# A change to a kernel

A Trainium2 kernel in Tile for eight cores. Each change is traced through the code before it is run; then its result is given, and at the end why.

## The inputs

From the reference program:

~~~python
D_MODEL = 1024
BATCH = 1
SEQ = 512
DEPTH = 1
CHUNK = 64
Q_BLOCK = 128
SB_HEADS = 8
SB_HEAD_DIM = 64
SB_WIDTH = SB_HEADS * SB_HEAD_DIM
CA_HEADS = 8
CA_HEAD_DIM = 64
CA_WIDTH = CA_HEADS * CA_HEAD_DIM
CA_LEFT_CHUNKS = 8
CA_BAND = (CA_LEFT_CHUNKS + 1) * CHUNK
REL_CLIP = 256
N_BRANCH = 2
PROJ_WIDTH = 3 * SB_WIDTH + 3 * CA_WIDTH
N_EXPERTS = 32
TOP_K = 4
D_EXPERT = D_MODEL
SWIGLU_ALPHA = 1.702
SWIGLU_LIMIT = 7.0
MOE_BLOCK = 128
RMS_EPS = 1e-6
N_MOD = 6
kernel_name = 'hybrid_stickbreak_chunkattn_moe_block'
_drawn_inputs = setup_float32
def setup_float32(seed: int = 0) -> dict:
    key = jax.random.key(0)
    ks = jax.random.split(key, 24)
    L, D, E, I = DEPTH, D_MODEL, N_EXPERTS, D_EXPERT
    nrm = lambda k, shape, s: jax.random.normal(k, shape, jnp.float32) * s
    return {
        'x': nrm(ks[0], (BATCH, SEQ, D), 1.0),
        'c': nrm(ks[1], (BATCH, D), 1.0),
        'w_ada': nrm(ks[2], (L, D, N_MOD * D), 0.25 * D ** -0.5),
        'b_ada': nrm(ks[3], (L, N_MOD * D), 0.02),
        'g_pre_mix': 1.0 + nrm(ks[4], (L, D), 0.05),
        'g_post_mix': 1.0 + nrm(ks[5], (L, D), 0.05),
        'w_in': nrm(ks[6], (L, D, PROJ_WIDTH), D ** -0.5),
        'rel_bias': nrm(ks[7], (L, CA_HEADS, 2 * REL_CLIP + 1), 0.5),
        'w_branch_sb': nrm(ks[8], (L, SB_WIDTH, D), SB_WIDTH ** -0.5),
        'w_branch_ca': nrm(ks[9], (L, CA_WIDTH, D), CA_WIDTH ** -0.5),
        'w_gate': nrm(ks[10], (L, D, N_BRANCH * D), D ** -0.5),
        'b_gate': nrm(ks[11], (L, N_BRANCH * D), 0.02),
        'w_out': nrm(ks[12], (L, D, D), D ** -0.5),
        'g_pre_ffn': 1.0 + nrm(ks[13], (L, D), 0.05),
        'g_post_ffn': 1.0 + nrm(ks[14], (L, D), 0.05),
        'w_router': nrm(ks[15], (L, D, E), D ** -0.5),
        'b_router': nrm(ks[16], (L, E), 0.01),
        'w_e1': nrm(ks[17], (L, E, D, 2 * I), D ** -0.5),
        'b_e1': nrm(ks[18], (L, E, 2 * I), 0.02),
        'w_e2': nrm(ks[19], (L, E, I, D), I ** -0.5),
        'b_e2': nrm(ks[20], (L, E, D), 0.02),
    }
def setup_float32(seed=0):
    import zlib
    import numpy as np
    out = dict(_drawn_inputs(seed))
    spreads = {}
    factors = {'b_gate': 8.0, 'g_post_ffn': 5.048, 'b_router': 3.111, 'b_e1': 8.0, 'b_e2': 8.0}
    for name, (base, spread) in spreads.items():
        noise = np.random.default_rng([zlib.crc32(name.encode()), seed]).standard_normal(out[name].shape)
        drawn = base * np.exp(spread * noise) if base else spread * noise
        out[name] = __import__('jax').numpy.asarray(drawn.astype(out[name].dtype))
    for name, factor in factors.items():
        out[name] = (out[name] * factor).astype(out[name].dtype)
    return out
def setup_inputs():
    return {k: jnp.asarray(v).astype(jnp.bfloat16) for k, v in setup_float32(0).items()}
~~~

## The kernel

This version passes the check below. Parts that the changes do not touch are left out, as marked.

~~~python
import math
from concourse import mybir, bass
F16, BF, F32, I32 = mybir.dt.float16, mybir.dt.bfloat16, mybir.dt.float32, mybir.dt.int32
ACT = mybir.ActivationFunctionType
OP = mybir.AluOpType
AX = mybir.AxisListType
ET = mybir.EngineType
A8 = ("core_a", "core_b", "hbm")
G8 = [list(range(8))]
NEG = -1.0e30
EPS = 1e-6
ALPHA = 1.702
LIM = 7.0
C = 256
CAP = 191
PK = 512
NS = 28
SLIM = ALPHA * LIM / (1.0 + math.exp(-ALPHA * LIM))
def input_shard_spec():
    return {
        "w_ada": (None, None, A8),
        "w_branch_sb": (None, None, A8),
        "w_branch_ca": (None, None, A8),
        "rel_bias": (None, A8, None),
        "w_e1": (None, A8, None, None),
        "b_e1": (None, A8, None),
        "w_e2": (None, A8, None, None),
        "b_e2": (None, A8, None),
    }
def dep(tc, a, b, sync=False, reason="order"):
    cls = mybir.DependencyClass.Sync if sync else mybir.DependencyClass.NoSync
    tc.add_manual_dep(a.ins, b.ins.name, mybir.DependencyInfo(cls, mybir.DependencyReason.DATA), reason=reason)
def kernel(tc, ins, outs):
# ... lines 34 to 36 left out
    mult, add = OP.mult, OP.add
    with tc.sbuf_pool(name="const", bufs=1) as cp, tc.sbuf_pool(name="big", bufs=1) as bp, \
            tc.sbuf_pool(name="keep", bufs=1) as kp, tc.psum_pool(name="ps", bufs=8) as pp:
        def bank(dt=F32, n=512, nm="bk"):
            return pp.tile([128, n], dt, name=nm, tag="bk")
        def slot(i, shape, dt, nm):
            return bp.tile(shape, dt, name=nm, tag=f"o{i}_{nm}", offset=4096 * i)
        def keep_warm(n, rhs, after=None):
            pw = bank(nm="warm")
            for _ in range(n):
                m_ = nc.tensor.matmul(pw[:], lhsT=rhs[:, 0:128], rhs=rhs, start=True, stop=True)
                if after is not None:
                    dep(tc, m_, after)
            return m_
# ... lines 51 to 53 left out
        cr = ep.tile([8, 128], BF, name="cr")
# ... lines 55 to 63 left out
        vr = ep.tile([90, 128], BF, name="vr")
# ... lines 65 to 69 left out
        for sl, part in enumerate([0, 3, 1, 4, 2, 5]):
            wins.append(nc.sync.dma_start(out=win[:, :, sl, :], in_=wv[:, :, bass.ds(pid * 64 + 512 * part, 64)]))
        rbrow = ep.tile([1, 640], BF, name="rbrow")
        nc.scalar.dma_start(out=rbrow[:, 0:384], in_=ins["rel_bias"][0, :, 129:513])
        nc.scalar.dma_start(out=vr[0:48, :], in_=rows(ins["b_ada"]))
        for i, nm in enumerate(["g_pre_mix", "g_post_mix", "g_pre_ffn", "g_post_ffn"]):
# ... lines 76 to 80 left out
        ve = ep.tile([96, 128], BF, name="ve")
        nc.sync.dma_start(out=ve[0:64, :], in_=ins["b_e1"][0].rearrange("e (k p) -> (e k) p", p=128))
        nc.sync.dma_start(out=ve[64:96, :], in_=ins["b_e2"][0].rearrange("e (k p) -> (e k) p", p=128))
        identf = cp.tile([128, 128], F32, name="identf")
# ... lines 85 to 87 left out
        identh = cp.tile([128, 128], F16, name="identh")
        identb = cp.tile([128, 128], BF, name="identb")
        nc.vector.tensor_copy(identb[:], identf[:])
        nc.vector.tensor_copy(identh[:], identf[:])
        mhalf = cp.tile([128, 4], F32, name="mhalf")
        nc.vector.memset(mhalf[:], -0.5)
        warm = cp.tile([128, 4], F32, name="warm")
        nc.scalar.activation(warm[:, 0:1], mhalf[:, 0:1], ACT.Softplus)
        ntri = cp.tile([128, 128], F16, name="ntri")
# ... lines 97 to 99 left out
        nones = cp.tile([128, 128], F16, name="nones")
        nc.vector.memset(nones[:], -1.0)
        cmask = cp.tile([128, 128], BF, name="cmask")
# ... lines 103 to 105 left out
        flipb = cp.tile([128, 128], BF, name="flipb")
# ... lines 107 to 109 left out
        ones_h = cp.tile([128, 64], F16, name="ones_h")
        nc.vector.memset(ones_h[:], 1.0)
        modT = kp.tile([128, 48], F32, name="modT")
        xo = kp.tile([128, 512], BF, name="xo")
        x1 = kp.tile([128, 512], F32, name="x1")
        gfrow = kp.tile([128, 512], F16, name="gfrow")
        bcol = kp.tile([128, 96], F32, name="bcol")
        H = kp.tile([128, 4, 1024], F16, name="H")
        wsel = kp.tile([128, 4, 4], F32, name="wsel")
        sil = [kp.tile([128, 2, C], BF, name=f"sil{i}") for i in range(2)]
        uu = [kp.tile([128, 2, C], BF, name=f"uu{i}") for i in range(2)]
        Yg = kp.tile([128, 8, PK + C], BF, name="Yg")
        Yt = kp.tile([128, 8, C], BF, name="Yt")
        wb = ep.tile([128, 8, 128], BF, name="wb")
# ... lines 124 to 128 left out
        wrt = ep.tile([128, 8, 32], BF, name="wrt")
        nc.sync.dma_start(out=wrt[:], in_=ins["w_router"][0].rearrange("(k p) n -> p k n", p=128))
        brt = ep.tile([1, 32], BF, name="brt")
# ... lines 132 to 141 left out
        cT = ep.tile([128, 8], BF, name="cT")
        nc.vector.tensor_copy(cT[:], pv[:, 0:8])
        mmine = ep.tile([128, 6], F32, name="mmine")
        mh = ep.tile([128, 6], F32, name="mh")
        def matvec(i):
            pm = bank()
            for j in range(6):
                for k in range(4 * i, 4 * i + 4):
                    nc.tensor.matmul(pm[:, j:j + 1], lhsT=wada[:, k, 128 * j:128 * j + 128], rhs=cT[:, k:k + 1],
                                     start=(k == 4 * i), stop=(k == 4 * i + 3))
            if i:
                dep(tc, wins[3], nc.vector.tensor_add(mmine[:], pm[:, 0:6], mh[:]), sync=True)
            else:
                nc.vector.tensor_copy(mh[:], pm[:, 0:6])
        matvec(0)
        ss = ep.tile([128, 4], F32, name="ss")
        rs = ep.tile([128, 4], F32, name="rs")
        junk = ep.tile([128, 1024], BF, name="junk")
        dg = ep.tile([128, 4, 128], F16, name="dg")
# ... lines 161 to 185 left out
        mall8 = ep.tile([128, 8, 6], F32, name="mall8")
# ... lines 187 to 191 left out
        vcol = ep.tile([128, 82], F32, name="vcol")
        nc.vector.tensor_copy(vcol[:], pv[:, 0:82])
        keep_warm(6, xnT[:, 0, :])
        gcol = ep.tile([128, 8], F32, name="gcol")
# ... lines 196 to 202 left out
        ext = nc.dram_tensor("rbext", [1, 640], BF)
# ... lines 204 to 206 left out
        tb = ep.tile([128, 512], BF, name="tb")
# ... lines 208 to 214 left out
        qT = ep.tile([128, 512], F16, name="qT")
        kT = ep.tile([128, 512], F16, name="kT")
        nc.scalar.mul(qT[:], pq[:], 0.125)
        kc = nc.vector.tensor_copy(kT[:], pk[:])
        dep(tc, nc.vector.memset(tb[0:64, 0:64], NEG), kc)
        def values(*cs):
            for c in cs:
                for k in range(8):
                    nc.tensor.matmul(pvv[:, 128 * c:128 * c + 128], lhsT=hT[:, k, 128 * c:128 * c + 128],
                                     rhs=win[:, k, 4:6, :], start=(k == 0), stop=(k == 7))
# ... lines 225 to 236 left out
        nmx = ep.tile([128, 4], F32, name="nmx")
        sm = ep.tile([128, 4], F32, name="sm")
        ds_ = ep.tile([128, 4, 128], F16, name="ds_")
# ... lines 240 to 249 left out
        v = ep.tile([128, 4, 128], F16, name="v")
# ... lines 251 to 267 left out
        oT = ep.tile([128, 512], F16, name="oT")
# ... lines 269 to 288 left out
        gt = ep.tile([128, 2, 512], F16, name="gt")
        hb = ep.tile([128, 2], F32, name="hb")
        nc.vector.tensor_scalar(hb[:], vcol[:, 80:82], 0.5, None, op0=mult)
        for g in range(2):
# ... lines 293 to 295 left out
            th = ep.tile([128, 512], F16, name="th", tag="th")
# ... lines 297 to 300 left out
        with tc.collective(replica_groups=G8, shared_outs=[oall[:]], sems=2) as cc:
# ... lines 302 to 304 left out
            for g in range(2):
                cc.wait_inc(cc.sems[g], inc, acquire=[oall[64 * g:64 * g + 64]])
        def piece(src):
            j = np_[0]
            np_[0] += 1
            t = slot(j % NS, [128, 8, 256], BF, f"w{j}")
            d = nc.sync.dma_start(out=t[:], in_=src)
            dep(tc, d, chain[-1])
            k = 2 if j < 16 else 3
            if len(chain) >= k:
                dep(tc, d, chain[-k], sync=True, reason="pace")
            chain.append(d)
            pieces.append(d)
            return t
        pieces = []
        W1, W2 = [], []
        def fetch(e):
            v1 = ins["w_e1"][0, bass.ds(e, 1)].rearrange("o (k p) n -> p (o k) n", p=128)
            v2 = ins["w_e2"][0, bass.ds(e, 1)].rearrange("o (k p) n -> p (o k) n", p=128)
            W1.append([[piece(v1[:, :, 1024 * g + 256 * q:1024 * g + 256 * q + 256]) for g in range(2)] for q in range(4)])
            W2.append([piece(v2[:, :, 256 * q:256 * q + 256]) for q in range(4)])
        for e in range(2):
            fetch(e)
        big256 = cp.tile([128, 2], F32, name="big256")
        nc.gpsimd.memset(big256[:, 0:1], 256.0)
        nc.gpsimd.memset(big256[:, 1:2], 384.0)
        ones_b = cp.tile([128, 128], BF, name="ones_b")
        dep(tc, nc.gpsimd.memset(ones_b[:], 1.0), kc)
        utri = cp.tile([128, 128], BF, name="utri")
        dep(tc, nc.gpsimd.memset(utri[:], 1.0), kc)
        nc.gpsimd.affine_select(out=utri[:], in_=utri[:], compare_op=OP.is_gt, fill=0.0, base=0,
                                pattern=[[1, 128]], channel_multiplier=-1)
        pairm = cp.tile([128, 128], F32, name="pairm")
        dep(tc, nc.gpsimd.tensor_add(pairm[:, 0:64], identf[:, 0:64], identf[:, 64:128]), kc)
        nc.gpsimd.tensor_copy(pairm[:, 64:128], pairm[:, 0:64])
        selm = cp.tile([128, 4, 64], BF, name="selm")
        dep(tc, nc.gpsimd.memset(selm[:], 0.0), kc)
        for R in range(8):
            nc.gpsimd.tensor_add(selm[:, 0, 0:16], selm[:, 0, 0:16], identb[:, 16 * R:16 * R + 16])
        for c in range(1, 4):
            nc.gpsimd.tensor_copy(selm[:, c, 16 * c:16 * c + 16], selm[:, 0, 0:16])
        iot = ep.tile([128, PK], I32, name="iot")
        dep(tc, nc.gpsimd.iota(iot[:], pattern=[[1, PK]], base=0, channel_multiplier=0), kc)
        ioth = cp.tile([128, PK], F16, name="ioth")
        nc.gpsimd.tensor_copy(ioth[:], iot[:])
        pv2 = bank(BF, 128)
        nc.tensor.transpose(pv2[:, 0:96], ve[:, :], identb[0:96, 0:96])
        nc.vector.tensor_copy(bcol[:], pv2[:, 0:96])
        nc.vector.tensor_scalar(bcol[:, 64:96], bcol[:, 64:96], ALPHA, None, op0=mult)
        for e in range(4):
            nc.vector.tensor_scalar(bcol[:, 16 * e:16 * e + 8], bcol[:, 16 * e:16 * e + 8], ALPHA, None, op0=mult)
            nc.vector.tensor_scalar(bcol[:, 16 * e + 8:16 * e + 16], bcol[:, 16 * e + 8:16 * e + 16], 1.0, None, op0=add)
        for t in uu + sil + [Yg, Yt]:
            dep(tc, nc.gpsimd.memset(t[:], 0.0), kc)
        py = [bank(nm="py"), bank(nm="py")]
        for g in range(2):
# ... lines 361 to 364 left out
        m1 = ep.tile([128, 2, 512], F16, name="m1")
        mT = ep.tile([128, 512], F16, name="mT")
# ... lines 367 to 369 left out
        vv = ep.tile([128, 4, 8], F32, name="vv")
        nc.vector.tensor_mul(vv[:, 0, :], modT[:, 16:24], vcol[:, 56:64])
        nc.vector.scalar_tensor_tensor(vv[:, 1, :], modT[:, 32:40], 1.0, vcol[:, 64:72], op0=add, op1=mult)
        nc.vector.tensor_copy(vv[:, 2, :], modT[:, 24:32])
        nc.vector.tensor_mul(vv[:, 3, :], modT[:, 40:48], vcol[:, 72:80])
        vrow = ep.tile([128, 3, 512], F16, name="vrow")
        vvh = ep.tile([128, 4, 8], F16, name="vvh")
        nc.vector.tensor_copy(vvh[:], vv[:])
        for i in range(4):
            pw = bank(nm="pw")
            for k in range(8):
                nc.tensor.matmul(pw[64 * (k // 4):64 * (k // 4) + 64, 128 * (k % 4):128 * (k % 4) + 128],
                                 lhsT=vvh[:, i, k:k + 1].to_broadcast([128, 64]), rhs=identh[:], start=True, stop=True)
            nc.scalar.copy(vrow[:, i, :] if i < 3 else gfrow[:], pw[:])
        mall = ep.tile([128, 8, 64], F16, name="mall")
        with tc.collective(replica_groups=G8, shared_outs=[mall[:]], sems=1) as cc:
# ... lines 386 to 394 left out
        def rstd(src, nm, meanwhile):
            s1 = ep.tile([128, 1], F32, name=nm + "a")
            nc.scalar.activation(junk[:, 0:512], src, ACT.Square, accum_out=s1[:])
            meanwhile()
            ps = bank(nm="prs")
            nc.tensor.matmul(ps[:, 0:1], lhsT=pairm[:], rhs=s1[:], start=True, stop=True)
            s2 = ep.tile([128, 1], F32, name=nm + "b")
            nc.vector.tensor_scalar(s2[:], ps[:, 0:1], 1.0 / 1024, EPS, op0=mult, op1=add)
            s3 = ep.tile([128, 1], F32, name=nm + "c")
            nc.gpsimd.tensor_tensor(s3[:], s2[:], mhalf[:, 0:1], op=OP.pow)
            return s3
        t1 = ep.tile([128, 512], F32, name="t1")
        r1 = rstd(px[:], "r1", lambda: nc.vector.tensor_mul(t1[:], px[:], vrow[:, 0, :]))
        nc.vector.scalar_tensor_tensor(x1[:], t1[:], r1[:], xo[:], op0=mult, op1=add)
        t2 = ep.tile([128, 512], F32, name="t2", tag="t1")
        r2 = rstd(x1[:], "r2", lambda: nc.vector.tensor_mul(t2[:], x1[:], vrow[:, 1, :]))
        h2h = ep.tile([128, 512], F16, name="h2h")
        hready = nc.vector.scalar_tensor_tensor(h2h[:], t2[:], r2[:], vrow[:, 2, :], op0=mult, op1=add)
        ph = bank(F16, nm="ph")
        for c in range(4):
            nc.tensor.transpose(ph[:, 128 * c:128 * c + 128], h2h[:, 128 * c:128 * c + 128], identh[:])
        h2T = ep.tile([128, 4, 128], F16, name="h2T")
        nc.scalar.copy(h2T[:].rearrange("p a b -> p (a b)"), ph[:])
        pl = bank(nm="pl")
        for k in range(8):
            nc.tensor.matmul(pl[0:64, 0:32], lhsT=h2T[:, k % 4, 64 * (k // 4):64 * (k // 4) + 64], rhs=wrt[:, k, :],
                             start=(k == 0), stop=False)
        nc.tensor.matmul(pl[0:64, 0:32], lhsT=ones_h[0:1, 0:64], rhs=brt[:], start=False, stop=True)
        lg = pl[0:64, 0:32]
        t8 = ep.tile([64, 8], F32, name="t8")
        nc.vector.max(t8[:], lg)
        nm = ep.tile([64, 1], F32, name="nm")
        nc.vector.tensor_scalar(nm[:], t8[:, 0:1], -1.0, None, op0=mult)
        el = ep.tile([64, 32], F32, name="el")
        nc.scalar.activation(el[:], lg, ACT.Exp, bias=nm[:])
        nc.scalar.activation(warm[0:64, 1:2], el[:, 0:1], ACT.Silu)
        wsum = ep.tile([64, 1], F32, name="wsum")
        wm = ep.tile([64, 32], F32, name="wm")
        nc.vector.scalar_tensor_tensor(wm[:], lg, t8[:, 3:4], el[:], op0=OP.is_ge, op1=mult, accum_out=wsum[:])
        nc.vector.reciprocal(wsum[:], wsum[:])
        wn = ep.tile([64, 32], F32, name="wn")
# ... lines 436 to 445 left out
        for j, d in milestones + [(13, wready)]:
            dep(tc, pieces[j], d, sync=True, reason="room for an exchange")
        ep_cm.__exit__(None, None, None)
        with tc.sbuf_pool(name="moe", bufs=1, reuse_waits="tile") as mp:
            Ps = [mp.tile([128, 4, C], BF, name=f"P{i}") for i in range(2)]
            PwT = mp.tile([128, 4, 512], BF, name="PwT")
            HI = mp.tile([128, 8, C], BF, name="hid")
            xs = [mp.tile([128, 8, C], BF, name=f"xs{i}") for i in range(2)]
            msk = mp.tile([128, 4, 4], BF, name="msk")
# ... lines 455 to 459 left out
            pc = bank(nm="pc")
            nc.tensor.matmul(pc[:, 0:16], lhsT=utri[:], rhs=f, start=True, stop=False)
            for c in range(1, 4):
                nc.tensor.matmul(pc[:, 4 * c:16], lhsT=ones_b[:], rhs=f[:, 0:16 - 4 * c], start=False, stop=(c == 3))
            nf = mp.tile([128, 4], F32, name="nf")
            bs = mp.tile([128, 4], F32, name="bs")
            nc.vector.memset(bs[:, 0:1], 0.0)
            nc.vector.memset(bs[:, 3:4], PK - 1.0)
            cnt = mp.tile([128, 16], I32, name="cnt")
            own = mp.tile([128, 9, 4], F32, name="own")
            turn = mp.tile([128, 9, 4], F32, name="turn")
# ... lines 471 to 473 left out
            why = "clamped to this range on the device"
            engs = (ET.PE, ET.Activation, ET.DVE)
            def load(col, engines, lo, hi):
                return nc.values_load(cnt[0:1, col:col + 1], engines=engines, min_val=lo, max_val=hi,
                                      skip_runtime_bounds_check_because=why)
            nc.vector.tensor_scalar(nf[:, 0:2], pn[:, 0:2], 1.0, float(CAP), op0=OP.max, op1=OP.min)
            nc.vector.tensor_copy(cnt[:, 0:2], nf[:, 0:2])
            fp = own[:].rearrange("p c e -> p (c e)")[:, 0:16]
            nc.vector.scalar_tensor_tensor(fp, pc[:, 0:16], 1.0, f, op0=add, op1=mult)
            nc.vector.tensor_scalar(fp, fp, -1.0, None, op0=add)
            for c in range(4):
                nc.vector.tensor_scalar(Ps[0][:, c, :], ioth[:, 0:C], posm[:, c, 0:1], None, op0=OP.is_equal)
            ns = [load(e, engs, 1, C) for e in (0, 1)]
            nc.vector.tensor_scalar(wa, wsel[:], 1.0 / ALPHA, None, op0=mult)
            Pg02 = slot(28, [128, 8, C], BF, "Pg02")
            Pg13 = bp.tile([128, 2048], BF, name="Pg13", tag="Pg13", offset=4096 * 29)
            part4 = lambda ap: ap.rearrange("p (c s) -> p c s", c=4)
            Pg = [(Pg02[:, 0:4, :], 0, 256), (part4(Pg13[:, 0:1536]), 0, 384), (Pg02[:, 4:8, :], 256, 512),
                  (part4(Pg13[:, 1536:2048]), 384, 512)]
            def weights(e, eng):
                t, lo, hi = Pg[e]
                return [eng.tensor_scalar(t[:, c, :], ioth[:, lo:hi], posg[:, c, e:e + 1], wap[:, c, e:e + 1],
                                          op0=OP.is_equal, op1=mult) for c in range(4)]
            bases = [0]
            jk = mp.tile([128, 512], BF, name="jk")
            t3 = mp.tile([128, 512], F32, name="t3")
            def transposed(js, ks, ye):
                for j in js:
                    pt = bank(BF, 1024, nm="ptr")
                    for i, k in enumerate(ks):
                        nc.tensor.transpose(pt[:, 128 * i:128 * i + 128], Yg[:, k, 128 * j:128 * j + 128], identb[:])
                    lo, hi = 128 * ks[0], 128 * (ks[-1] + 1)
                    if len(ks) == 8:
                        nc.scalar.copy(ye[:, j, 0:512], pt[:, 0:512])
                        nc.vector.tensor_copy(ye[:, j, 512:1024], pt[:, 512:1024])
                    elif j % 2:
                        nc.vector.tensor_copy(ye[:, j, lo:hi], pt[:, 0:512])
                    else:
                        nc.scalar.copy(ye[:, j, lo:hi], pt[:, 0:512])
            lastc = [None]
            def spread(q):
                pt = bank(BF, 1024, nm="ptq")
                for k in range(2):
                    nc.tensor.transpose(pt[:, 128 * k:128 * k + 128], Yg[:, 2 * q + k, 384:512], identb[:])
                (nc.vector.tensor_copy if q % 2 else nc.scalar.copy)(ye[:, 3, 256 * q:256 * q + 256], pt[:, 0:256])
            def gather(q):
                for c2 in range(2):
                    pf = bank(nm="pfq")
                    for c in (2 * c2, 2 * c2 + 1):
                        lastc[0] = nc.tensor.matmul(pf[:, 256 * (c % 2):256 * (c % 2) + 256], lhsT=PwT[:, 3, 128 * c:128 * c + 128],
                                                    rhs=ye[:, 3, 256 * q:256 * q + 256], start=True, stop=True)
                    (nc.vector.tensor_copy if c2 else nc.scalar.copy)(partq[q][:, 2 * c2:2 * c2 + 2, :],
                                                                      pf[:].rearrange("p (c f) -> p c f", c=2))
                cc.remote_dma_broadcast_einops(pallq[q][:], partq[q][:], remote_sem=cc.sems[2 + q],
                                               rearrange="R (S t) c f -> S (R t) c f")
            tmps = [mp.tile([128, 512], BF, name=f"tmp{i}") for i in range(3)]
            spare = []
            def combined(js, hh, ye, part, more=False, cs=range(4)):
                for c in cs:
                    pf = bank(nm="pf")
                    for j in js:
                        lastc[0] = nc.tensor.matmul(pf[:], lhsT=PwT[:, j, 128 * c:128 * c + 128], rhs=ye[:, j, 512 * hh:512 * hh + 512],
                                                    start=(j == js[0]), stop=(j == js[-1]))
                    if more:
                        if c % 2 and len(spare) < 3:
                            tmp = tmps[len(spare)]
                            nc.scalar.copy(tmp[:], pf[:])
                            spare.append(nc.gpsimd.tensor_add(part[:, c, :], part[:, c, :], tmp[:]))
                        else:
                            nc.vector.tensor_add(part[:, c, :], part[:, c, :], pf[:])
                    elif c % 2:
                        nc.vector.tensor_copy(part[:, c, :], pf[:])
                    else:
                        nc.scalar.copy(part[:, c, :], pf[:])
            def weights_t(j):
                pw = bank(BF, 1024, nm="pw2")
                t, lo, hi = Pg[(1, 1, 2, 3)[j]]
                for c in range(4):
                    nc.tensor.transpose(pw[:, 128 * c:128 * c + 128], t[:, c, 128 * j - lo:128 * j - lo + 128], identb[:])
                nc.scalar.copy(PwT[:, j, :], pw[:, 0:512])
            def together(e, lo, hi):
                a, la, _ = Pg[e]
                b, lb, _ = Pg[e + 1]
                nc.gpsimd.tensor_add(b[:, :, lo - lb:hi - lb], b[:, :, lo - lb:hi - lb], a[:, :, lo - la:hi - la])
            ye = slot(31, [128, 4, 1024], BF, "ye")
            parts = [slot(33 if i == 0 else 19 + i, [128, 4, 512], BF, f"part{i}") for i in range(2)]
            ALLE = (ET.PE, ET.Activation, ET.DVE, ET.Pool, ET.SP)
            regs, back = [], []
            def registers(e):
                n = ns[e]
                ptr, dtr, atr = nc.tensor.shape_register(e), nc.vector.shape_register(e), nc.scalar.shape_register(e)
                nc.tensor.move_shape([ptr], [[(1, n)]])
                nc.vector.move_shape([dtr], [[(1, n)]])
                nc.scalar.move_shape([atr], [[(1, n)]])
                d2 = nc.vector.shape_register(4 + e)
                nc.vector.move_shape([d2], [[(1, n), (C, 2)]])
                regs.append((ptr, dtr, atr, d2))
                if e == 3:
                    for i, eng in enumerate((nc.scalar, nc.vector)):
                        back.append(eng.shape_register(4 if i == 0 else 8))
                        eng.move_shape([back[i]], [[(-1, n)]])
                if e in (1, 2):
                    bases.append(load(4 + e, (ET.DVE,), 256 * (e - 1), PK - 1))
            registers(0)
            lastx = [None]
            def dispatch(e):
                ptr, dtr, atr, d2 = regs[e]
                X, P = xs[e % 2], Ps[e % 2]
                for c in range(4):
                    if e:
                        dep(tc, nc.vector.tensor_scalar(P[:, c, :], ioth[:, 0:C], posp[:, c, e:e + 1], None, op0=OP.is_equal), lastx[0])
                for kk in range(4):
                    pd = bank(nm="pd")
                    for k2 in range(2):
                        k = 2 * kk + k2
                        for c in range(4):
                            nc.tensor.matmul(pd[:, C * k2:C * k2 + C].shape_from_register(ptr), lhsT=H[:, c, 128 * k:128 * k + 128],
                                             rhs=P[:, c, :].shape_from_register(ptr), start=(c == 0), stop=(c == 3))
                    lastx[0] = nc.vector.tensor_copy(X[:, 2 * kk:2 * kk + 2, :].shape_from_register(d2),
                                                     pd[:].rearrange("p (a b) -> p a b", a=2).shape_from_register(d2))
                if e == 2:
                    for i_ in weights(2, nc.vector) + weights(3, nc.vector):
                        dep(tc, i_, lastx[0])
                    together(1, 256, 384)
                    together(2, 384, 512)
            wl = bp.tile([128, 8, 2, 128], BF, name="wl", tag="wl", offset=4096 * 21)
            wl2 = bp.tile([128, 8, 128], BF, name="wl2", tag="wl2", offset=4096 * 22)
            Xl = bp.tile([128, 8, 128], BF, name="Xl", tag="Xl", offset=4096 * 27)
            Hl = bp.tile([128, 8, 128], BF, name="Hl", tag="Hl", offset=4096 * 27 + 2048)
            Yl = bp.tile([128, 128], BF, name="Yl", tag="Yl", offset=4096 * 31)
            yl = bp.tile([128, 1024], BF, name="yl", tag="yl", offset=4096 * 31 + 2048)
            Pl = bp.tile([128, 4, 128], BF, name="Pl", tag="Pl", offset=4096 * 32)
            Pv = bp.tile([128, 4, 128], BF, name="Pv", tag="Pv", offset=4096 * 32 + 1024)
            Pt = bp.tile([128, 512], BF, name="Pt", tag="Pt", offset=4096 * 32 + 2048)
            Sl = bp.tile([128, 128], BF, name="Sl", tag="Sl", offset=4096 * 32 + 3072)
            Ul = bp.tile([128, 128], BF, name="Ul", tag="Ul", offset=4096 * 32 + 3328)
            vl = mp.tile([128, 40], F32, name="vl")
            def leftover(most):
                w1v = ins["w_e1"][0].rearrange("e (k p) (g n) -> p e k g n", p=128, g=2)
                w2v = ins["w_e2"][0].rearrange("e (k p) n -> p e k n", p=128)
                with tc.For_i(0, 4, 1) as e:
# ... lines 615 to 620 left out
                    with tc.For_i(0, most, 1):
                        for c in range(4):
                            nc.vector.tensor_scalar(Pl[:, c, :], ioth[:, 0:128], vl[:, c:c + 1], None, op0=OP.is_equal)
                            nc.vector.tensor_scalar(Pv[:, c, :], ioth[:, 0:128], vl[:, c:c + 1], vl[:, 4 + c:5 + c],
                                                    op0=OP.is_equal, op1=mult)
                        nc.vector.tensor_scalar(vl[:, 0:4], vl[:, 0:4], -128.0, None, op0=add)
                        pw = bank(nm="pwl")
                        for c in range(4):
                            nc.tensor.matmul(pw[:, 128 * c:128 * c + 128], lhsT=Pv[:, c, :], rhs=identb[:], start=True, stop=True)
                        nc.vector.tensor_copy(Pt[:], pw[:])
                        with tc.For_i(0, 8, 1) as i:
                            pd = bank(nm="pdl")
# ... lines 633 to 636 left out
                        with tc.For_i(0, 8, 1) as i:
# ... lines 638 to 646 left out
                            nc.scalar.activation(Sl[:], ph[:, 0:128], ACT.Silu, scale=ALPHA, bias=vl[:, 33:34])
                            nc.vector.tensor_scalar(Ul[:], ph[:, 128:256], vl[:, 34:35], 1.0 + LIM, op0=add, op1=OP.min)
                            nc.vector.tensor_scalar(Ul[:], Ul[:], 1.0 - LIM, None, op0=OP.max)
                            nc.vector.tensor_scalar(Sl[:], Sl[:], SLIM, None, op0=OP.min)
                            nc.vector.tensor_mul(Hl[:, bass.ds(i, 1), :].rearrange("p o n -> p (o n)"), Sl[:], Ul[:])
                        with tc.For_i(0, 8, 1) as i:
# ... lines 653 to 656 left out
                            nc.vector.tensor_copy(vl[:, 35:36], vl[:, bass.ds(i + 24, 1)])
                            nc.vector.tensor_scalar(Yl[:], py[:, 0:128], vl[:, 35:36], None, op0=add)
                            pt = bank(BF, 1024, nm="ptl")
                            nc.tensor.transpose(pt[:, 0:128], Yl[:], identb[:])
                            nc.vector.tensor_copy(yl[:, bass.ds(i * 128, 128)], pt[:, 0:128])
                        with tc.For_i(0, 4, 1) as i:
                            for hh in range(2):
                                pf = bank(nm="pfl")
                                nc.tensor.matmul(pf[:], lhsT=Pt[:, bass.ds(i * 128, 128)], rhs=yl[:, 512 * hh:512 * hh + 512], start=True, stop=True)
                                mine = parts[hh][:, bass.ds(i, 1), :].rearrange("p o n -> p (o n)")
                                nc.vector.tensor_add(mine, mine, pf[:])
            dispatch(0)
            sw = mp.tile([128, 1], F32, name="sw")
            dep(tc, nc.vector.tensor_tensor(sw[:], nall[:, 3:4], nall[:, 2:3], op=OP.is_gt), lastx[0])
            nc.vector.tensor_scalar(cnt[:, 9:10], sw[:], 2.0, None, op0=add)
            nc.vector.tensor_scalar(cnt[:, 10:11], sw[:], -1.0, 3.0, op0=mult, op1=add)
            def swapped(eng, a, b, x, y, d):
                eng.tensor_sub(d, b, a)
                eng.tensor_scalar(d, d, sw[:], None, op0=mult)
                eng.tensor_add(x, a, d)
                eng.tensor_sub(y, b, d)
            dw = mp.tile([128, 9], F32, name="dw")
            nc.vector.tensor_copy(turn[:, :, 0:2], own[:, :, 0:2])
            swapped(nc.vector, own[:, :, 2], own[:, :, 3], turn[:, :, 2], turn[:, :, 3], dw[:])
            nc.vector.tensor_scalar(nf[:, 2:4], nallp[:, 2:4], 1.0, float(C), op0=OP.max, op1=OP.min)
            nc.vector.tensor_copy(bs[:, 1:2], nf[:, 0:1])
            nc.vector.scalar_tensor_tensor(bs[:, 2:3], nf[:, 0:1], nf[:, 1:2], big256[:, 0:1], op0=add, op1=OP.max)
            room = mp.tile([128, 2], F32, name="room")
            nc.vector.tensor_scalar(room[:, 0:1], bs[:, 2:3], -1.0, float(PK - 1), op0=mult, op1=add)
            nc.vector.tensor_tensor(nf[:, 2:3], nf[:, 2:3], room[:, 0:1], op=OP.min)
            nc.vector.scalar_tensor_tensor(room[:, 1:2], bs[:, 2:3], nf[:, 2:3], big256[:, 1:2], op0=add, op1=OP.max)
            nc.vector.tensor_scalar(room[:, 1:2], room[:, 1:2], -1.0, float(PK), op0=mult, op1=add)
            nc.vector.tensor_tensor(nf[:, 3:4], nf[:, 3:4], room[:, 1:2], op=OP.min)
            nc.vector.tensor_copy(cnt[:, 2:4], nf[:, 2:4])
            nc.vector.tensor_copy(cnt[:, 4:7], bs[:, 0:3])
            left = mp.tile([128, 4], F32, name="left")
            nleft = mp.tile([128, 8], F32, name="nleft")
            nc.vector.tensor_sub(left[:], nallp, nf[:])
            nc.vector.tensor_scalar(nleft[:, 0:4], left[:], 0.0, None, op0=OP.is_gt)
            for j in range(1, 4):
                nc.vector.scalar_tensor_tensor(nleft[:, 0:4], left[:], 128.0 * j, nleft[:, 0:4], op0=OP.is_gt, op1=add)
            nc.vector.tensor_reduce(nleft[:, 5:6], nleft[:, 0:4], axis=AX.X, op=OP.max)
            nc.vector.tensor_copy(cnt[:, 8:9], nleft[:, 5:6])
            posg = mp.tile([128, 4, 4], F32, name="posg")
            okf = mp.tile([128, 4, 4], F32, name="okf")
            nc.vector.tensor_tensor(okf[:], posp, nf[:].unsqueeze(1).to_broadcast([128, 4, 4]), op=OP.is_lt)
            nc.vector.scalar_tensor_tensor(okf[:], posp, 0.0, okf[:], op0=OP.is_ge, op1=mult)
            nc.vector.tensor_tensor(posg[:, :, 0:3], posp[:, :, 0:3], bs[:, 0:3].unsqueeze(1).to_broadcast([128, 4, 3]), op=add)
            nc.vector.tensor_scalar(posg[:, :, 3], posp[:, :, 3], -1.0, bs[:, 3:4], op0=mult, op1=add)
            nc.vector.scalar_tensor_tensor(posg[:], posg[:], 1.0, okf[:], op0=add, op1=mult)
            nc.vector.tensor_scalar(posg[:], posg[:], -1.0, None, op0=add)
            weights(0, nc.gpsimd)
            weights(1, nc.gpsimd)
            together(0, 0, 256)
            nfo = mp.tile([128, 4], F32, name="nfo")
            db = mp.tile([128, 16], F32, name="db")
            bcp = mp.tile([128, 96], F32, name="bcp")
            nc.gpsimd.tensor_copy(nfo[:, 0:2], nf[:, 0:2])
            swapped(nc.gpsimd, nf[:, 2:3], nf[:, 3:4], nfo[:, 2:3], nfo[:, 3:4], db[:, 0:1])
            nc.gpsimd.tensor_copy(bcp[:, 0:32], bcol[:, 0:32])
            nc.gpsimd.tensor_copy(bcp[:, 64:80], bcol[:, 64:80])
            for o, n in ((32, 16), (80, 8)):
                a, b = slice(o, o + n), slice(o + n, o + 2 * n)
                swapped(nc.gpsimd, bcol[:, a], bcol[:, b], bcp[:, a], bcp[:, b], db[:, 0:n])
            for col in (9, 10):
                fetch(load(col, (ET.SP,), 2, 3))
            ns += [load(e, engs, 1, (C, C // 2)[e - 2]) for e in (2, 3)]
            for e in range(1, 4):
                registers(e)
            most = load(8, tuple(ALLE), 0, 4)
            for e in range(4):
                ptr, dtr, atr, d2 = regs[e]
                X = xs[e % 2]
                bc = bcp if e > 1 else bcol
                for q in range(4):
                    S, U = sil[q % 2], uu[q % 2]
                    for i2 in range(2):
                        i = 2 * q + i2
                        ph = bank(nm="phid")
                        for g in range(2):
                            for k in range(8):
                                last1 = nc.tensor.matmul(ph[:, C * g:C * g + C].shape_from_register(ptr),
                                                 lhsT=W1[e][q][g][:, k, 128 * i2:128 * i2 + 128],
                                                 rhs=X[:, k, :].shape_from_register(ptr), start=(k == 0), stop=(k == 7))
                        nc.scalar.activation(S[:, i2, :].shape_from_register(atr), ph[:, 0:C].shape_from_register(atr),
                                             ACT.Silu, scale=ALPHA, bias=bc[:, 16 * e + i:16 * e + i + 1])
                        nc.scalar.activation(U[:, i2, :].shape_from_register(atr), ph[:, C:2 * C].shape_from_register(atr),
                                             ACT.Identity, bias=bc[:, 16 * e + 8 + i:16 * e + 9 + i])
                    nc.vector.tensor_scalar(U[:].shape_from_register(d2), U[:].shape_from_register(d2), 1.0 - LIM, 1.0 + LIM,
                                            op0=OP.max, op1=OP.min)
                    nc.vector.tensor_scalar(S[:].shape_from_register(d2), S[:].shape_from_register(d2), SLIM, None, op0=OP.min)
                    nc.vector.tensor_mul(HI[:, 2 * q:2 * q + 2, :], S[:], U[:])
                    if e == 2 and q == 0:
                        transposed((0, 1), range(8), ye)
                    elif e == 2 and q < 3:
                        combined((0, 1), q - 1, ye, parts[q - 1])
                    elif e == 3 and q == 0:
                        transposed((2,), range(8), ye)
                    elif e == 3:
                        for i in ((0, 1, 2), (3, 4, 5), (6, 7))[q - 1]:
                            combined((2,), i // 4, ye, parts[i // 4], True, (i % 4,))
                if e < 3:
                    dispatch(e + 1)
                if e:
                    for j in ((), (0, 1), (2, 3), ())[e]:
                        weights_t(j)
                if e == 3:
                    warmed = keep_warm(5, H[:, 0, 0:512], last1)
                for q in range(4):
                    py = bank(nm="py2")
                    for k2 in range(2):
                        for k in range(8):
                            mm = nc.tensor.matmul(py[:, C * k2:C * k2 + C].shape_from_register(ptr),
                                                  lhsT=W2[e][q][:, k, 128 * k2:128 * k2 + 128],
                                                  rhs=HI[:, k, :].shape_from_register(ptr), start=(k == 0), stop=(k == 7))
                            if e == 3:
                                dep(tc, mm, warmed)
                    for k2 in range(2):
                        k = 2 * q + k2
                        if e == 3:
                            reg, yb = (atr, dtr)[k2], bcp[:, 88 + k:89 + k]
                            yd = Yg[:, k, PK - 1:PK - 1 - C // 2:-1].shape_from_register(back[k2])
                            ys = py[:, C * k2:C * k2 + C // 2].shape_from_register(reg)
                            if k2:
                                nc.vector.tensor_scalar(yd, ys, yb, None, op0=add)
                            else:
                                nc.scalar.activation(yd, ys, ACT.Identity, bias=yb)
                            continue
                        nc.scalar.activation(Yt[:, k, :].shape_from_register(atr), py[:, C * k2:C * k2 + C].shape_from_register(atr),
                                             ACT.Identity, bias=bc[:, 64 + 8 * e + k:65 + 8 * e + k])
                    if e == 2 and q == 1:
# ... lines 788 to 790 left out
                        quarter = lambda nm, o: [bp.tile([128, 4, 256], BF, name=f"{nm}{i}", tag=f"{nm}{i}", offset=4096 * o + 2048 * i)
# ... lines 792 to 795 left out
                        cc = cc_cm.__enter__()
                    if e == 2 and q % 2:
                        s = slice(2 * q - 2, 2 * q + 2)
                        nc.vector.tensor_copy(Yg[:, s, bass.ds(bases[e], C)], Yt[:, s, :])
                    if e == 3:
                        if q == 0:
                            for i in range(2):
                                send = nc.gpsimd.tensor_copy(parts[i][0:1, 0, 0:1], parts[i][0:1, 0, 0:1])
                                dep(tc, send, pieces[-2], sync=True)
                                dep(tc, send, spare[-1])
                                inc = cc.remote_dma_broadcast_einops(palls[i][:], parts[i][:], remote_sem=cc.sems[i],
                                                                     rearrange="R (S t) c f -> S (R t) c f")
                        if q == 3:
                            spread(0)
                            spread(1)
                            gather(0)
                            spread(2)
                            gather(1)
                            spread(3)
                            gather(2)
                            gather(3)
                if e < 2:
                    nc.vector.tensor_copy(Yg[:, :, bass.ds(bases[e], C)] if e else Yg[:, :, 0:C], Yt[:])
            arrived = palls + pallq
            for i in range(6):
                cc.wait_inc(cc.sems[i], inc, acquire=[arrived[i][:]])
            cc_cm.__exit__(None, None, None)
            s1 = mp.tile([128, 2], F32, name="s1")
            pff = [bank(nm="pff") for _ in range(4)]
            for i in range(6):
                for q in ((0, 1), (2, 3), (0,), (1,), (2,), (3,))[i]:
                    hh, x = q // 2, q % 2
                    h = slice(64 * hh, 64 * hh + 64)
                    for c in range(4):
                        mm = nc.tensor.matmul(pff[q][h, 0:256], lhsT=selm[:, c, :],
                                              rhs=arrived[i][:, c, 256 * x:256 * x + 256] if i < 2 else arrived[i][:, c, :],
                                              start=(c == 0 and i < 2), stop=(c == 3 and i >= 2))
                        dep(tc, mm, lastc[0])
                    if i >= 2:
                        nc.scalar.activation(jk[h, 0:256], pff[q][h, 0:256], ACT.Square, accum_out=s1[h, x:x + 1])
# ... lines 836 to 839 left out
            s2 = mp.tile([128, 1], F32, name="s2")
            nc.vector.tensor_scalar(s2[:], prs[:, 0:1], 1.0 / 1024, EPS, op0=mult, op1=add)
            s3 = mp.tile([128, 1], F32, name="s3")
            nc.gpsimd.tensor_tensor(s3[:], s2[:], mhalf[:, 0:1], op=OP.pow)
            ob = mp.tile([128, 512], BF, name="ob")
# ... lines 845 to 847 left out
            with tc.collective(replica_groups=G8, shared_outs=[oa[:]], sems=4) as cc:
                for i, (x, hh) in enumerate(cut):
                    h, f = at(x, hh)
                    if hh == 0:
                        nc.vector.scalar_tensor_tensor(ob[:, f], t3[:, f], s3[:], x1[:, f], op0=mult, op1=add)
                    inc = cc.remote_dma_broadcast_einops(oa[h, :, f], ob[h, f], remote_sem=cc.sems[i], repeat="R p f -> S p R f")
                for i, (x, hh) in enumerate(cut):
# ... lines 855 to 861 left out
~~~

## The check

Each version is built for the chip and then run in the instruction-level simulator with its race detector on. The run must end, and the outputs must be finite and agree with the reference within bounds. A version can fail by a data race, a semaphore race, a deadlock, NaN or inf, wrong values, a read of memory that it has not written, or a refusal by the build. The simulator fills memory that was never written with NaN and refuses most reads of bytes that still belong to an earlier tile. Tile gives a tile its slot at its first write; tiles of one tag take their slots in the order in which the code first writes them, while other ready work may be reordered; a deadlock over slots is found when the kernel is built. The race detector takes semaphore waits and drains, with what follows from them, as order. Queue order serves between TensorE's matmuls and transposes, except in the row-tile case below; on another engine it does not order a compute instruction's write after an earlier compute instruction's read, whatever the distance. It also counts as data races, when nothing orders them, two engines on one PSUM bank and 32-partition quadrant, reads included; two matmuls from different row tiles of one tiling mode into one bank and quadrant; and two Pool instructions in which different Q7 cores both read or both write the same 16 partitions, the cores being counted from each operand's start partition. A wait on an engine's compute instruction covers its earlier compute instructions. Most reads of SBUF or PSUM bytes last written under another tensor's name are refused, padding included.

## Change 1, to the kernel above

~~~diff
--- before.py
+++ after.py
@@ -528,6 +528,7 @@
                                                rearrange="R (S t) c f -> S (R t) c f")
             tmps = [mp.tile([128, 512], BF, name=f"tmp{i}") for i in range(3)]
             spare = []
+            made = None
             def combined(js, hh, ye, part, more=False, cs=range(4)):
                 for c in cs:
                     pf = bank(nm="pf")
@@ -540,7 +541,7 @@
                             nc.scalar.copy(tmp[:], pf[:])
                             spare.append(nc.gpsimd.tensor_add(part[:, c, :], part[:, c, :], tmp[:]))
                         else:
-                            nc.vector.tensor_add(part[:, c, :], part[:, c, :], pf[:])
+                            dep(tc, nc.vector.tensor_add(part[:, c, :], part[:, c, :], pf[:]), made)
                     elif c % 2:
                         nc.vector.tensor_copy(part[:, c, :], pf[:])
                     else:
@@ -697,6 +698,10 @@
                 nc.vector.scalar_tensor_tensor(nleft[:, 0:4], left[:], 128.0 * j, nleft[:, 0:4], op0=OP.is_gt, op1=add)
             nc.vector.tensor_reduce(nleft[:, 5:6], nleft[:, 0:4], axis=AX.X, op=OP.max)
             nc.vector.tensor_copy(cnt[:, 8:9], nleft[:, 5:6])
+            nc.vector.tensor_reduce(nleft[:, 6:7], nf[:], axis=AX.X, op=add)
+            nc.vector.tensor_scalar(nleft[:, 6:7], nleft[:, 6:7], -8.0, 8.0 * 330, op0=mult, op1=add)
+            nc.vector.tensor_scalar(nleft[:, 6:7], nleft[:, 6:7], 4.0, 512.0, op0=OP.max, op1=OP.min)
+            nc.vector.tensor_copy(cnt[:, 11:12], nleft[:, 6:7])
             posg = mp.tile([128, 4, 4], F32, name="posg")
             okf = mp.tile([128, 4, 4], F32, name="okf")
             nc.vector.tensor_tensor(okf[:], posp, nf[:].unsqueeze(1).to_broadcast([128, 4, 4]), op=OP.is_lt)
@@ -724,6 +729,15 @@
             for e in range(1, 4):
                 registers(e)
             most = load(8, tuple(ALLE), 0, 4)
+            spin = nc.tensor.shape_register(4)
+            nc.tensor.move_shape([spin], [[(1, load(11, (ET.PE,), 4, 512))]])
+            def filler(n, after):
+                pw = bank(nm="fill")
+                for _ in range(n):
+                    m_ = nc.tensor.matmul(pw[:].shape_from_register(spin), lhsT=H[:, 0, 0:128],
+                                          rhs=H[:, 0, 0:512].shape_from_register(spin), start=True, stop=True)
+                    dep(tc, m_, after)
+                return m_
             for e in range(4):
                 ptr, dtr, atr, d2 = regs[e]
                 X = xs[e % 2]
@@ -745,7 +759,7 @@
                     nc.vector.tensor_scalar(U[:].shape_from_register(d2), U[:].shape_from_register(d2), 1.0 - LIM, 1.0 + LIM,
                                             op0=OP.max, op1=OP.min)
                     nc.vector.tensor_scalar(S[:].shape_from_register(d2), S[:].shape_from_register(d2), SLIM, None, op0=OP.min)
-                    nc.vector.tensor_mul(HI[:, 2 * q:2 * q + 2, :], S[:], U[:])
+                    made = nc.vector.tensor_mul(HI[:, 2 * q:2 * q + 2, :], S[:], U[:])
                     if e == 2 and q == 0:
                         transposed((0, 1), range(8), ye)
                     elif e == 2 and q < 3:
@@ -755,6 +769,8 @@
                     elif e == 3:
                         for i in ((0, 1, 2), (3, 4, 5), (6, 7))[q - 1]:
                             combined((2,), i // 4, ye, parts[i // 4], True, (i % 4,))
+                    if e == 3 and q < 3:
+                        filler(3, last1)
                 if e < 3:
                     dispatch(e + 1)
                 if e:
@@ -771,6 +787,8 @@
                                                   rhs=HI[:, k, :].shape_from_register(ptr), start=(k == 0), stop=(k == 7))
                             if e == 3:
                                 dep(tc, mm, warmed)
+                    if e == 3 and q < 3:
+                        warmed = filler(3, mm)
                     for k2 in range(2):
                         k = 2 * q + k2
                         if e == 3:
@@ -808,10 +826,10 @@
                         if q == 3:
                             spread(0)
                             spread(1)
+                            spread(2)
                             gather(0)
-                            spread(2)
+                            spread(3)
                             gather(1)
-                            spread(3)
                             gather(2)
                             gather(3)
                 if e < 2:
~~~

### Trace

1. Diff in order.
 - `made = None` is a Python name in the kernel's scope.
 - In `combined`, the DVE `tensor_add` on `part` and `pf` gains a NoSync edge to `made`.
 - Four DVE operations write `nleft[:, 6:7]` and `cnt[:, 11:12]`.
 - `spin` is TensorE shape register 4, set from a load of `cnt[0:1, 11]`. `filler` takes a "bk" PSUM bank named `fill` and runs matmuls on `H`.
 - `made` is bound to each `tensor_mul` into `HI`.
 - `filler(3, last1)` runs at e=3, q=0..2 of the hidden stage.
 - `warmed = filler(3, mm)` runs at e=3, q=0..2 of the output stage.
 - The tail order becomes spread 0,1,2, gather 0, spread 3, gathers 1,2,3.

2. Can `made` be None when `dep` reads it? The edge sits under `if more:`. The printed calls with `more` set are `combined((2,), i // 4, ye, parts[i // 4], True, (i % 4,))`, at e=3, q=1..3. The line `made = nc.vector.tensor_mul(HI[...])` comes earlier in the same trip. `combined` is a closure over the kernel's `made`, so at q=1 it finds the multiply of e=3, q=1. The e=2 calls have `more=False` and never reach the edge.

3. Can the new edge close a cycle? The add waits for `made` of the same q. That multiply needs S and U, which come from the `phid` matmuls of this q. It also needs `HI` free, that is, the e=2 output matmuls finished. All of these stand earlier in the code. At q=1, i=0,1,2: c=0 goes to DVE with the edge, c=1 goes through `tmps[0]` and Pool, c=2 goes to DVE. At q=2, i=3 and i=5 take `tmps[1]` and `tmps[2]`. At q=3, i=6 and i=7 (c=2, 3) go to DVE, since `len(spare)` is 3. So `spare[-1]` still exists when `dep(tc, send, spare[-1])` needs it. The edge points backward, and both ends are DVE. The add's data inputs (`part`, `pf`) do not come from `made`, so a NoSync edge is enough for what it asks.

4. Count arithmetic. `nleft` is [128, 8] F32: columns 0:4 are written earlier, 5 holds the max and 6 was unused. The reduce reads all of `nf[:]`; columns 0:2 were written before `dispatch(0)`, and columns 2 and 3 by the `room` lines above. With a sum of 256 the value is -2048+2640 = 592, clamped to 512. With a sum of 330 it is 0, raised to 4. With a sum of 300 it is 240. The sum is a whole number, so the conversion to I32 in `cnt[:, 11:12]` is exact. `load(11, (ET.PE,), 4, 512)` declares the same range as `OP.max` 4 then `OP.min` 512. `cnt` has 16 columns. Printed use is 0..6 and 8..10, so 11 is free in the printed lines.

5. Are those DVE operations ordered? Each after the first reads what its neighbour just wrote. The Trainium skill's VectorE page says the DRAIN does not make a same-engine read-after-write safe. The operands are tiles with no hand-made synchronisation, so Tile's RAW tracking gives the waits. The load of `cnt` by PE is likewise tracked against the `tensor_copy` into column 11. Nothing later writes `nleft` column 6, and `nf` is only read after this point (Pool's `nfo` lines read it). This closes.

6. Does `shape_register(4)` collide? `registers(e)` uses TensorE registers 0..3 through `nc.tensor.shape_register(e)`. The 4 and 8 in `back`, and 4+e in `d2`, belong to `nc.scalar` and `nc.vector`. The `nc.tensor` register 4 therefore has no printed second user. VectorE reaches index 8 in this kernel; TensorE's own limit is not printed. The move is traced before the e loop and before every filler.

7. Operands of the filler. The stationary is `H[:, 0, 0:128]` F16, the moving `H[:, 0, 0:512]` F16 with count n in 4..512. The output `pw[:]` is [128, 512] F32, one 2 KiB bank. K=128 and M=128, so the whole array and all four quadrants take part. At n=512 the last column is 511, inside both tensors. `H` is complete before this, because `dispatch` reads it. `start=True` clears bits only in the fill bank. Could that spoil an open group? Two live tiles never share a bank, and `phid` and `py2` have their own.

8. Slots. Tag "bk" has 8 banks. At e=3, q=1, first writes run: phid, phid, three `pf`, `fill`. The `pf` banks free after their adds or copy; `fill` frees after its third matmul, as nothing reads it. At q=0 the order is phid, phid, two `ptr` from `transposed((2,), ...)` at most (one j gives one bank), `fill`. In the output stage it is py2, fill, py2, fill, py2, fill, py2. Could `fill` wait for a bank whose release waits for something behind it? Its predecessors release through evacuations whose inputs are earlier matmuls, and step 3 showed the delayed adds also depend only backward. No cycle forms.

9. Edges around `warmed`. The first `warmed` is `keep_warm(5, ..., last1)`. For q=0 the 16 py2 matmuls follow it; then `filler(3, mm)` follows the last of them. At q=1 each `mm` follows that filler, and so on to q=3, which has no filler after it. All edges are TensorE to TensorE and follow code order. `last1` at q=0..2 is the last hidden matmul of that trip, already traced.

10. Stale bytes. Could a later tile in the fill's bank read columns that bear the fill's name? `ys` reads through `atr`/`dtr` with count n[3], and the py2 matmuls wrote count n[3] through `ptr`. `ptq` writes 0:256 and is copied 0:256. `pfq` writes 512 and is copied 512. `pff[q]` writes and reads columns 0:256 per half. Reads match writes; a partial fill bank exposes nothing.

11. The tail. `spread(2)` reads `Yg[:, 4:6, 384:512]`, into which the e=3, q=2 evacuations wrote; `spread(3)` reads k=6,7, written into just above at q=3. Each writes its own `ye[:, 3, 256q:...]`. `gather(0)` reads columns 0:256 and `gather(1)` 256:512, both spread before. Gathers stay in order 0..3 on `cc.sems[2 + q]`, so send order, increments and the six `wait_inc` calls are unchanged. Banks: three `ptq`, two `pfq`, one `ptq`, six `pfq`, each evacuated by an earlier-traced copy. `lastc[0]` still ends at the last gather.

12. The call of `leftover` is among lines left out; the filler stands after that place and shares no tile with it in the printed lines.

13. Weighing: no fault followed. The riskiest new access is the register-shaped filler into the shared bank pool. `pw = bank(nm="fill")` gives it its own bank, and the clamp with `OP.max` 4 and `OP.min` 512 bounds it. What remains is an unseen limit on registers. The forecast is that the version passes.

Verdict before the run: it passes the check (chance of passing: 88 in 100).

### Result

The version was refused by the build.

~~~text
AssertionError: this matmul with shape_from_register operands is refused. Verified on hardware, with 128 partitions in rhs and in out at tile_position (0, 0): bf16 without a perf_mode; fp8 DoubleRow / DoubleRowSwInterleave without is_transpose. Got perf_mode=None, rhs dtype float16, 128 partitions in rhs and 128 in out at (0, 0), is_transpose=false on TRN2
~~~

## Trying a fix

The message refuses a matmul whose operands use shape_from_register: with no perf_mode the verified form is bf16, and it got rhs dtype float16, with 128 partitions in rhs and out. Only `filler`, added by the change, fits. Its `rhs=H[:, 0, 0:512].shape_from_register(spin)` reads `H`, an F16 tile. `keep_warm` may stream `H` because its shape is fixed, and `dispatch` uses `H` only as lhsT beside bf16 `P`. The hidden and output matmuls also stream bf16 `X` and `HI`. The repair has to supply 512 written bf16 columns on 128 partitions, and no later writer held up by the fillers. `PwT[:, 0, :]` fits: `weights_t(0)` fills all 512 columns at e=1, and no printed line rewrites it. `xs` may hold unwritten columns, and `sil` and `uu` are rewritten.

~~~diff
--- before.py
+++ after.py
@@ -736,5 +736,5 @@
                 for _ in range(n):
                     m_ = nc.tensor.matmul(pw[:].shape_from_register(spin), lhsT=H[:, 0, 0:128],
-                                          rhs=H[:, 0, 0:512].shape_from_register(spin), start=True, stop=True)
+                                          rhs=PwT[:, 0, :].shape_from_register(spin), start=True, stop=True)
                     dep(tc, m_, after)
                 return m_
~~~

The moving operand becomes bf16 while lhsT stays F16, the pairing `dispatch` already builds. `PwT[:, 0, :]` is contiguous, holds exactly the 512 columns that `spin` can reach, and was written two experts earlier, so no NaN and no backward wait arises. Tile sizes, PSUM banks and NoSync edges stay as they were. What remains is a fault hidden behind the refusal: a limit on TensorE shape registers, the extra load into PE, or a left-out use of `cnt` column 11. None is indicated by a printed line. Chance of passing: 86 in 100.

The patched version passed the check.

The pass confirms that a bf16 moving operand clears the refusal with `H` left as the F16 stationary operand. It also shows that TensorE register 4, the extra load and `cnt` column 11 build and run, though the run tests no single hunk alone. The patched version was not run on a chip. The patch cures the fault for the check, adds no order edge, and keeps each part of the change. No second printed place needs it.

## Why change 1 failed

The rule that decides the case comes from the message: on TRN2, without a `perf_mode`, the register-shaped matmul that the build accepts streams bf16. It binds the moving operand, as `dispatch` shows with its float16 `lhsT`. Before the change the printed lines kept to it: each register-shaped rhs was a BF tile, and float16 `H` was streamed only with a fixed shape, in `keep_warm`.

On a chip. The build refuses this version, so no program exists and nothing reaches a chip.

The trace in hindsight. Step 7 went wrong. It wrote "the moving `H[:, 0, 0:512]` F16 with count n in 4..512", then checked bounds, partitions and accumulation bits, and took for granted that a register-shaped matmul takes any dtype an ordinary one takes.

The printed code gave a warning, though not the rule: in the register-shaped matmuls float16 `H` stands only as `lhsT`. The filler was the first printed one to stream it. Step 13 called this access the riskiest, yet closed it on bank and range alone, and named an unseen limit on registers as what remained. The patched version kept that register and passed.

One smaller slip changed nothing. Step 8 counts "two `ptr`" at q=0 while noting that one j gives one bank, and one is right.

To carry over. When a change adds a matmul with `shape_from_register` operands, check the dtype of its rhs against the accepted cases in the message (bf16 without a `perf_mode`, or the fp8 DoubleRow forms without `is_transpose`), and its partitions and tile position too: 128 in rhs and in out at (0, 0). A float16 tile accepted as `lhsT`, or as rhs of a fixed-shape matmul, does not show that it may be the register-shaped rhs.
